# A change to a kernel

A Trainium2 kernel in raw Bass. Each change is traced through the code before it is run; then its result is given, and at the end why.

## The inputs

From the reference program:

~~~python
D_MODEL = 1024
BATCH = 1
SEQ = 128
DEPTH = 1
DEC_BATCH = 1
DEC_SEQ = 1024
PAST_LEN = 128
GRID_W = 64
H_A = 8
N_A = 64
D_A = H_A * N_A
H_B = 8
N_B = 64
D_B = H_B * N_B
LORA_W = 64
LORA_A = 64
LORA_G = 128
D_A_COLS = 3 * D_A + LORA_W + LORA_A + LORA_G
D_IN = D_A_COLS + 3 * D_B
WIN_R = 8
WIN_C = 16
N_EXPERTS = 16
EC_FACTOR = 2
D_EXPERT = 2816
RMS_EPS = 1e-6
GN_EPS = 64e-5
ATTN_SCALE = N_B ** -0.5
NEG_INF = -1e30
kernel_name = 'hybrid_rwkv7_natten_ec_diffusion_step'
_drawn_inputs = setup_inputs
def setup_inputs(seed: int = 0) -> dict:
    key = jax.random.key(seed)
    ks = jax.random.split(key, 40)
    nrm = lambda i, shape, s: jax.random.normal(ks[i], shape, jnp.float32) * s
    return {
        'x_prompt': nrm(0, (BATCH, SEQ, D_MODEL), 1.0),
        'x_sample': nrm(1, (DEC_BATCH, DEC_SEQ, D_MODEL), 1.0),
        'cache_na_k': nrm(2, (DEC_BATCH, DEPTH, PAST_LEN, H_B, N_B), 1.0),
        'cache_na_v': nrm(3, (DEC_BATCH, DEPTH, PAST_LEN, H_B, N_B), 1.0),
        'state_rwkv': nrm(4, (DEC_BATCH, DEPTH, 2, H_A, N_A, N_A), 0.5),
        'c': nrm(5, (DEC_BATCH, D_MODEL), 1.0),
        'c_ctx': nrm(6, (D_MODEL,), 1.0),
        'final_norm_g': 1.0 + nrm(7, (D_MODEL,), 0.05),
        'norm1_g': 1.0 + nrm(8, (DEPTH, D_MODEL), 0.05),
        'norm2_g': 1.0 + nrm(9, (DEPTH, D_MODEL), 0.05),
        'w_mod': nrm(10, (DEPTH, D_MODEL, 6 * D_MODEL), D_MODEL ** -0.5),
        'b_mod': nrm(11, (DEPTH, 6 * D_MODEL), 0.01),
        'w_in': nrm(12, (DEPTH, D_MODEL, D_IN), D_MODEL ** -0.5),
        'mu_prev': jax.random.uniform(ks[13], (DEPTH, D_A_COLS), jnp.float32, 0.0, 0.5),
        'mu_next': jax.random.uniform(ks[14], (DEPTH, D_A_COLS), jnp.float32, 0.0, 0.5),
        'w0': nrm(15, (DEPTH, 2, D_A), 0.5),
        'w_up': nrm(16, (DEPTH, 2, LORA_W, D_A), LORA_W ** -0.5),
        'a0': nrm(17, (DEPTH, 2, D_A), 0.5),
        'a_up': nrm(18, (DEPTH, 2, LORA_A, D_A), LORA_A ** -0.5),
        'g_up': nrm(19, (DEPTH, LORA_G, D_A), LORA_G ** -0.5),
        'k_k': 0.85 + nrm(20, (DEPTH, D_A), 0.05),
        'k_a': 1.0 + nrm(21, (DEPTH, D_A), 0.05),
        'r_k': nrm(22, (DEPTH, H_A, N_A), 0.1),
        'gn_g': 1.0 + nrm(23, (DEPTH, D_A), 0.05),
        'gn_b': nrm(24, (DEPTH, D_A), 0.01),
        'rpb': nrm(25, (DEPTH, H_B, 2 * WIN_R - 1, 2 * WIN_C - 1), 0.1),
        'w_out': nrm(26, (DEPTH, D_MODEL, D_MODEL), D_MODEL ** -0.5),
        'router': nrm(27, (DEPTH, D_MODEL, N_EXPERTS), D_MODEL ** -0.5),
        'e_gate': nrm(28, (DEPTH, N_EXPERTS, D_MODEL, D_EXPERT), D_MODEL ** -0.5),
        'e_up': nrm(29, (DEPTH, N_EXPERTS, D_MODEL, D_EXPERT), D_MODEL ** -0.5),
        'e_down': nrm(30, (DEPTH, N_EXPERTS, D_EXPERT, D_MODEL), D_EXPERT ** -0.5),
    }
def setup_inputs(seed=0):
    import zlib
    import numpy as np
    out = dict(_drawn_inputs(seed))
    spreads = {}
    factors = {'state_rwkv': 6.437, 'b_mod': 2.846, 'gn_g': 2.879, 'gn_b': 23.551, 'rpb': 3.77}
    for name, (base, spread) in spreads.items():
        noise = np.random.default_rng([zlib.crc32(name.encode()), seed]).standard_normal(out[name].shape)
        drawn = base * np.exp(spread * noise) if base else spread * noise
        out[name] = __import__('jax').numpy.asarray(drawn.astype(out[name].dtype))
    for name, factor in factors.items():
        out[name] = (out[name] * factor).astype(out[name].dtype)
    return out
~~~

## The kernel

This version passes the check below. Parts that the changes do not touch are left out, as marked.

~~~python
from contextlib import ExitStack
import concourse.bass as bass
from concourse import mybir
F32 = mybir.dt.float32
BF16 = mybir.dt.bfloat16
I32 = mybir.dt.int32
U32 = mybir.dt.uint32
ALU = mybir.AluOpType
ACT = mybir.ActivationFunctionType
AX = mybir.AxisListType
P = 128
D = 1024
KD = D // P
NS = 1024
NP = 128
NT = NS + NP
TILES = NT // P
CH = 64
CHUNKS = NT // CH
HEADS = 8
HN = 64
DA = HEADS * HN
PAIRS = HEADS // 2
# ... lines 24 to 38 left out
DECAY = 0.6065306597126334
PIECES = [(0, 512), (512, 512), (1024, 128)]
# ... lines 41 to 46 stand in the diff
        self.passed = nc.alloc_semaphore("passed")
        self.bank = [ctx.enter_context(nc.psum_tensor(f"bank{i}", [P, 512], F32)) for i in range(8)]
    def sb(self, name, shape, dt=F32, ctx=None):
        return (ctx or self.ctx).enter_context(self.nc.sbuf_tensor(name, shape, dt))
    def sem(self, name):
        self.sems.append(self.nc.alloc_semaphore(name))
        return self.sems[-1]
# ... lines 54 to 62 left out
    def __init__(self, eng, sem, chip=None):
        self.eng, self.sem, self.base, self.count, self.chip = eng, sem, 0, 0, chip
# ... lines 65 to 79 left out
def head(K, A):
    nc = K.nc
    GC = 2048
    GROUPS = 6 * D // GC
    WB = 8
    TW = 32
    CT = GC // 512
    ctx = ExitStack()
    with ctx:
        def sb(name, shape, dt=F32):
            return K.sb("h_" + name, shape, dt, ctx=ctx)
        def sem(name):
            return K.sem("h_" + name)
        vrows = sb("vrows", [V_ROWS, P])
        bias = sb("bias", [P, GROUPS, 512])
# ... lines 95 to 100 left out
        low = sb("low", [P, 2, P])
# ... lines 102 to 109 stand in the diff
        w_in = [sem(f"w_in{i}") for i in range(WB)]
# ... lines 111 to 114 left out
        slab, mm_ok, mod_ok, mt_ps, s1_ok, out_ok = (sem(n) for n in ("slab_used", "mod_mm", "mod_ok", "modT_psum",
# ... lines 116 to 121 stand in the diff
                wv = A["w_mod"].rearrange("l (k p) n -> p (l k) n", p=P)
                def slabs(first, last):
                    for n in range(first, last):
                        if n >= WB:
                            sp.wait_ge(slab, n - WB + 1)
                        g, k = divmod(n, KD)
                        sp.dma_start(wbuf[n % WB][:, :], wv[:, k, g * GC:(g + 1) * GC]).then_inc(w_in[n % WB], 16)
# ... lines 129 to 133 left out
                for j in range(CT):
# ... lines 135 to 141 stand in the diff
                        part, k = 2 * g + j // 2, 4 * (j % 2)
                        sp.dma_start(bass.AP(tensor=K.dram["mod_rows"].tensor, offset=part * 2 * D + k * 2 * P,
# ... lines 144 to 149 stand in the diff
                for col, value in ((0, EPS), (1, KK_EPS), (2, GN_EPS)):
                    pool.memset(K.eps[:, col:col + 1], value)
# ... lines 152 to 154 left out
                pool.memset(bias[:, :, :], 0.0).then_inc(bias_0, 1)
# ... lines 156 to 174 left out
            def _(act):
# ... lines 176 to 191 left out
                for i in range(TILES):
# ... lines 193 to 195 left out
                    nc.scalar.activation(K.hT[:, 4:8, i * P:(i + 1) * P],
                                         bank[1 + 2 * (i % 3)][:, :].rearrange("p (k t) -> p k t", t=P),
                                         ACT.Copy).then_inc(a_ok, 1)
                act.wait_ge(s1_ok, 1)
# ... lines 200 to 207 stand in the diff
                link = Link(dve, v_chain)
                link(V.memset(cond[:, :, :], 0.0))
                dve.wait_ge(v_t, 1)
                V.tensor_copy(K.vecT[:, :], bank[6][:, 0:V_ROWS]).then_inc(vec_ok, 1)
# ... lines 212 to 225 left out
                def biased(g):
                    dve.wait_ge(mm_ok, g + 1)
                    V.tensor_tensor(mod[:, g, :], bank[6 + g % 2][:, :], bias[:, g, :], ALU.add).then_inc(mod_ok, 1)
# ... lines 229 to 242 left out
                V.tensor_tensor(K.s1[:, :, :], K.s1[:, :, :], g, ALU.mult).then_inc(s1_ok, 1)
                dve.wait_ge(s1_ok, 1)
# ... lines 245 to 252 stand in the diff
                for h in range(2):
# ... lines 254 to 256 left out
                for lev in range(6):
                    link(V.tensor_scalar(cmp[:, :], xorf[:, :], float(2 ** (lev + 1)), None, ALU.is_lt))
                    link(V.scalar_tensor_tensor(cmp[:, :], xorf[:, :], float(2 ** lev), cmp[:, :], ALU.is_ge, ALU.mult))
                    for d in range(2):
                        for h in range(2):
                            hs = slice(h * CH, (h + 1) * CH)
# ... lines 263 to 270 stand in the diff
                pe.wait_ge(rows_in, 16 * 14)
# ... lines 272 to 284 left out
                for g in range(GROUPS):
                    if g == 2:
                        pe.wait_ge(mod_ok, 1)
                    for k in range(KD):
                        n = g * KD + k
                        pe.wait_ge(w_in[n % WB], 16 * (n // WB + 1))
                        for j in range(CT):
                            last = nc.tensor.matmul(bank[6 + g % 2][TW * j:TW * (j + 1), :], cond[:, k, :],
# ... lines 293 to 298 stand in the diff
                        pe.wait_ge(mod_ok, 1)
# ... lines 300 to 303 left out
                        pe.wait_ge(s1_ok, 1)
# ... lines 305 to 318 stand in the diff
            return K.sb("r_" + name, shape, dt, ctx=ctx)
# ... lines 320 to 336 stand in the diff
        Q, R = [QR[d][:, 0, :] for d in range(2)], [QR[d][:, 1, :] for d in range(2)]
        B, KB = ([sb(f"{n}{d}", [P, NT]) for d in range(2)] for n in "BK")
# ... lines 339 to 349 left out
        Z, U, S, SK, ST = (sb(n, [P, 2, HN]) for n in ("Z", "U", "S", "SK", "ST"))
        HS = [slice(h * HN, (h + 1) * HN) for h in range(2)]
        bank = K.bank
        def sem(name):
            return K.sem("r_" + name)
        w_in = [sem(f"w_in{i}") for i in range(2)]
        up_in, st_in = sem("up_in"), sem("state_in")
        prow_ok, rpb_in, spread_ok = sem("prow_ok"), sem("rpb_in"), sem("spread_ok")
        rawd = sem("raw_copied")
        shifted = sem("shifted")
        lora_ok = sem("lora_ok")
        v_chain = sem("dve_chain")
        piece_ok, sel_in, sel_ok = sem("piece_projected"), sem("selT_in"), sem("selT_ok")
# ... lines 363 to 369 left out
        var_ps, root_ok, prep_ok, pair_ok = sem("var_psum"), sem("root_ok"), sem("prep_ok"), sem("pair_ok")
# ... lines 371 to 385 left out
        w_in_v = A["w_in"].rearrange("l (k p) n -> p (l k) n", p=P)
# ... lines 387 to 393 left out
# ... lines 394 to 434 stand in the diff
                            sp.dma_start(wblk[i][:, :, :], w_in_v[:, :, c:c + P]).then_inc(w_in[i], 16)
                    sp.wait_ge(st_out, p + 1)
                    for d in range(2):
                        sp.dma_start(A["new_s"][0, 0, d, 2 * p:2 * p + 2, :, :]
# ... lines 439 to 446 stand in the diff
                    for c in pieces:
                        at, n = PIECES[c]
                        for kc in chunks:
                            last = nc.tensor.matmul(bank[first + c][:, 0:n], wblk[buf][:, kc, :],
                                                    K.hT[:, kc, at:at + n], start=(kc == 0), stop=(kc == KD - 1))
                        if KD - 1 in chunks:
                            last.then_inc(piece_ok, 1)
# ... lines 454 to 468 left out
                def heads_back(first):
                    for j in range(3):
                        rows = slice(32 * j, 32 * (j + 1))
# ... lines 472 to 483 stand in the diff
                        for hs in HS:
                            last = nc.tensor.matmul(bank[6][hs, d * HN:(d + 1) * HN], S[hs, d, :], K.idc[hs, :],
# ... lines 486 to 501 left out
                for p in range(PAIRS):
# ... lines 503 to 511 stand in the diff
                    project(0, 3, pieces=[0], chunks=range(4, KD))
                    project(0, 3, pieces=[1])
                    if p:
# ... lines 515 to 524 stand in the diff
                    pe.wait_ge(ag_ok, p * 2 + 1)
                    gates(1, slice(0, HN)).then_inc(wg_ps, 1)
# ... lines 527 to 540 stand in the diff
                        for hs in HS:
                            last = nc.tensor.matmul(bank[6][hs, d * HN:(d + 1) * HN], ST[hs, d, :], K.idc[hs, :],
                                                    start=True, stop=True)
                    last.then_inc(st_t, 1)
# ... lines 545 to 551 stand in the diff
                            at = piece(d, 2 * g + i)
                            for q, src in enumerate((B[d], KB[d])):
# ... lines 554 to 659 left out
                    def state_S(j):
# ... lines 661 to 674 left out
# ... lines 675 to 681 stand in the diff
# ... lines 682 to 721 left out
                        if g < GR:
                            level_Y(g, 4)
                            PV_KV(g)
# ... lines 725 to 732 stand in the diff
                    for c, (at, m) in enumerate(PIECES):
                        dst = at + SAMPLE if at < NS else PROMPT
                        last = nc.scalar.activation(raw[:, dst:dst + m], bank[first + c][:, 0:m], ACT.Copy)
                    last.then_inc(rawd, 1)
                def full(out, first, func, **kw):
                    for c, (at, m) in enumerate(PIECES):
                        last = nc.scalar.activation(out[:, at:at + m], bank[first + c][:, 0:m], func, **kw)
# ... lines 740 to 754 stand in the diff
                    return last
                def finish(p):
# ... lines 757 to 759 left out
                    nc.scalar.activation(rs[0:96, :], bank[0][0:96, 0:THIRD], ACT.Sqrt, bias=K.eps[0:96, 2:3],
                                         scale=1.0 / HN).then_inc(root_ok, 1)
                for p in range(PAIRS):
                    pv, pc = pv2[p % 2], pc2[p % 2]
                    def block_piece(i, c):
# ... lines 765 to 772 stand in the diff
                        if c == 2:
                            last.then_inc(rawd, 1)
                    def decays(d):
# ... lines 776 to 780 left out
                        nc.scalar.activation(e12[:, d, :], mid[:, d, 1, :], ACT.Exp,
                                             scale=-DECAY).then_inc(exps_ok, 1)
                    if p:
                        finish(p - 1)
# ... lines 785 to 790 stand in the diff
                    gates(aa, bias=pv[:, 8:9]).then_inc(ag_ok, 1)
                    act.wait_ge(pair_ok, p + 1)
                    act.wait_ge(ag_ok, p * 2 + 1)
# ... lines 794 to 800 stand in the diff
                      .then_inc(nroot_ok, 1)
                    act.wait_ge(wg_ps, p * 2 + 2)
                    gates(sig, bias=pv[:, 7:8]).then_inc(wg_ok, 1)
# ... lines 804 to 871 left out
            def _(pool):
                pool.memset(prow[:, :], 0.0).then_inc(prow_ok, 1)
# ... lines 874 to 880 stand in the diff
                    pool.wait_ge(aff_ok, p * 2 + 2)
                    nc.gpsimd.tensor_tensor(kds[:, :], kds[:, :], aa[:, :], ALU.add).then_inc(kds_ok, 1)
            @block.vector
# ... lines 884 to 894 stand in the diff
                    link(last)
                def neighbours(out, mp, mn):
                    for s, at, n in SEGS:
                        last = V.scalar_tensor_tensor(out[:, at:at + n], raw[:, s - 1:s - 1 + n], mp,
                                                      out[:, at:at + n], ALU.mult, ALU.add)
                    link(last)
                    for s, at, n in SEGS:
# ... lines 902 to 915 stand in the diff
                                       [:, :, p:p + 1].rearrange("p v q -> p (v q)")))
# ... lines 917 to 922 stand in the diff
                    V.tensor_copy(ST[:, :, :].rearrange("p d n -> p (d n)"), bank[6][:, 0:P]).then_inc(st_out, 1)
                    dve.wait_ge(o_ok, p * STEPS + STEPS)
                    V.tensor_tensor(t0[:, :], t0[:, :], t1[:, :], ALU.add).then_inc(y_sum, 1)
# ... lines 926 to 957 left out
                def cumulated(p, d):
# ... lines 959 to 972 left out
                    if d:
                        V.tensor_tensor(t0[:, :], t1[:, :], sig[:, :], ALU.add).then_inc(exps_in, 1)
                    else:
# ... lines 976 to 988 stand in the diff
# ... lines 989 to 991 left out
# ... lines 992 to 998 stand in the diff
# ... lines 999 to 1009 left out
# ... lines 1010 to 1016 stand in the diff
# ... lines 1017 to 1136 left out
def attention(K, A):
    nc = K.nc
    ctx = ExitStack()
# ... lines 1140 to 1153 left out
    with ctx:
        def sb(name, shape, dt=F32):
            return K.sb("t_" + name, shape, dt, ctx=ctx)
        def sem(name):
            return K.sem("t_" + name)
        wblk = K.wblk + [sb("wq", [P, KD, P])]
# ... lines 1160 to 1172 left out
        bank = K.bank
        w_in = [sem(f"w_in{i}") for i in range(3)]
        ck_in, cv_in, tab_in = sem("ckeys_in"), [sem(f"cvals_in{i}") for i in range(2)], [sem(f"tab_in{i}") for i in range(2)]
        tab_ok = sem("tab_ok")
        proj, t_ps, t_ok = sem("proj"), sem("tok_psum"), sem("tok_ok")
# ... lines 1178 to 1182 left out
        o_ps, o_ok, wo_in = sem("O_psum"), sem("O_ok"), sem("wo_in")
# ... lines 1184 to 1190 stand in the diff
            return p * per + i
        with nc.Block() as block:
# ... lines 1193 to 1267 left out
            def _(pe):
# ... lines 1269 to 1288 left out
                def token_major(p, u):
                    out = turn_bank(p, u)
                    if u == 5:
                        pe.wait_ge(k_ok, count(p, 3, 3))
                        if p == 0:
                            pe.wait_ge(t_ok, 2)
                        nc.tensor.transpose(out[:, 0:P], k[p % 2][:, NS:NT], K.ident[:, :]).then_inc(t_ps, 1)
                        return
                    pe.wait_ge(v_ok, count(p, 3, u + 1))
                    if p == 0 and u == 2:
                        pe.wait_ge(t_ok, 1)
                    for i, t in enumerate(range(4 * u, min(4 * u + 4, TILES))):
                        last = nc.tensor.transpose(out[:, i * P:(i + 1) * P], v[:, t * P:(t + 1) * P], K.ident[:, :])
                    if u == 2:
                        pe.wait_ge(ck_in, 16 * (p + 1))
                        last = nc.tensor.transpose(out[:, P:2 * P], ckrow[:, :], K.ident[:, :])
                    last.then_inc(t_ps, 1)
# ... lines 1306 to 1353 left out
                def weighted(U):
# ... lines 1355 to 1364 left out
                    for j, (at, n, vals, b) in enumerate(todo):
                        for h, hs in enumerate(HS):
# ... lines 1367 to 1376 stand in the diff
# ... lines 1377 to 1392 left out
            def _(act):
                def keys(p, c):
                    at, m = PIECES[c]
                    act.wait_ge(proj, count(p, 9, 4 + c))
                    nc.scalar.activation(k[p % 2][:, at:at + m], piece_bank(p, 3 + c)[:, 0:m], ACT.Copy).then_inc(k_ok, 1)
                def token_major(p, u):
                    act.wait_ge(t_ps, count(p, 4, TURNS.index(u) + 1))
                    src = turn_bank(p, u)
                    if u < 2:
                        nc.scalar.activation(vtok[p % 2][:, 4 * u:4 * u + 4, :].rearrange("p a b -> p (a b)"), src[:, :],
                                             ACT.Copy).then_inc(t_ok, 1)
                    elif u == 2:
                        nc.scalar.activation(vtok[p % 2][:, TILES - 1, :], src[:, 0:P], ACT.Copy)
                        nc.scalar.activation(ck[p % 2][:, :], src[:, P:2 * P], ACT.Copy).then_inc(t_ok, 1)
                    else:
                        if p:
                            act.wait_ge(kv_st, 32 * p)
                        nc.scalar.activation(kout[:, :], src[:, 0:P], ACT.Copy).then_inc(t_ok, 1)
# ... lines 1411 to 1425 left out
                def normalised(U, h):
                    i, n = 2 * (U % NU) + h, width(U)
                    act.wait_ge(r_ok, 2 * U + h + 1)
                    nc.scalar.activation(pr[U % 2][h][:, 0:n], pr[U % 2][h][:, 0:n], ACT.Copy,
                                         scale=st[:, 2, i:i + 1]).then_inc(n_ok, 1)
                def heads_out(U):
# ... lines 1432 to 1443 stand in the diff
                for h in range(2):
# ... lines 1445 to 1534 left out
def mod_row(K, part, s, n=P):
# ... lines 1536 to 1538 left out
    ctx = ExitStack()
    with ctx:
        def sb(name, shape, dt=F32):
            return K.sb("o_" + name, shape, dt, ctx=ctx)
        def sem(name):
            return K.sem("o_" + name)
# ... lines 1545 to 1550 left out
        junk = sb("junk", [P, D])
# ... lines 1552 to 1554 left out
        bank = K.bank
# ... lines 1556 to 1712 left out
    ctx = ExitStack()
# ... lines 1714 to 1757 left out
def experts(K, A):
    nc = K.nc
    ctx = ExitStack()
    DUO = 2
    ND = FB // DUO
    DEPTH = 6
# ... lines 1764 to 1766 left out
        def sb(name, shape, dt=F32):
            return K.sb("e_" + name, shape, dt, ctx=ctx)
        def sem(name):
            return K.sem("e_" + name)
# ... lines 1771 to 1784 left out
        bank = K.bank
        w_in = [sem(f"w_in{i}") for i in range(DEPTH)]
# ... lines 1787 to 2097 left out
                def scaled(e, j):
                    n = slice(j * 512, (j + 1) * 512)
                    dve.wait_ge(y_ps, 2 * e + j + 1)
                    if e and j == 0:
                        dve.wait_ge(sc, 16 * e)
                    V.scalar_tensor_tensor(ye[:, n], bank[3 + j][:, :], K.gate[:, e:e + 1], gt2[:, n], ALU.mult,
                                           ALU.mult).then_inc(s_ok, 1)
# ... lines 2105 to 2188 left out
def trunk(nc, A):
    ctx = ExitStack()
    with ctx:
        K = Chip(nc, ctx)
# ... lines 2193 to 2196 left out
        K.ident = K.sb("ident", [P, P])
        K.eps = K.sb("eps", [P, 3])
        K.vecT = K.sb("vecT", [P, V_ROWS])
        K.modT = K.sb("modT", [P, 16, 2])
        K.s1 = K.sb("s1", [P, KD, 2])
        K.affT = K.sb("affT", [NE, NT])
        K.idx = K.sb("idx", [P, NE], U32)
        K.idxp = K.sb("idxp", [CAPP, NE], U32)
        K.gate = K.sb("gate", [P, NE])
        K.gatep = K.sb("gatep", [CAPP, NE])
        K.idxq = K.sb("idxq", [P, 2], U32)
        K.gateq = K.sb("gateq", [P, 2])
        mixed = ExitStack()
        with mixed:
# ... lines 2211 to 2213 left out
            K.yA = K.sb("yA", [P, PAIRS, NT], ctx=mixed)
            K.wblk = [K.sb(f"wblk{i}", [P, KD, P], ctx=mixed) for i in range(2)]
            scan = ExitStack()
            with scan:
                K.head_ones = K.sb("head_ones", [P, P], ctx=scan)
                K.idc = K.sb("idc", [P, CH], ctx=scan)
# ... lines 2220 to 2225 stand in the diff
                K.next_stage()
# ... lines 2227 to 2240 left out
def kernel(**inputs):
# ... lines 2242 to 2245 left out
    arrays, A = {}, {}
    for name in _INS:
        a = np.ascontiguousarray(inputs[name])
        arrays["in_" + name] = a
        A[name] = nc.dram_tensor("in_" + name, a.shape, mybir.dt.from_np(a.dtype), kind="ExternalInput").ap()
    for name, shape in _OUTS:
        A[name] = nc.dram_tensor("out_" + name, shape, F32, kind="ExternalOutput").ap()
# ... lines 2253 to 2255 left out
~~~

## The check

Each version is built for the chip and then run in the instruction-level simulator with its race detector on. The run must end, and the outputs must be finite and agree with the reference within bounds. A version can fail by a data race, a semaphore race, a deadlock, NaN or inf, wrong values, a read of memory that it has not written, or a refusal by the build. The simulator fills memory that was never written with NaN and refuses most reads of bytes that still belong to an earlier tile.

## Change 1, to the kernel above

~~~diff
--- before.py
+++ after.py
@@ -41,6 +41,9 @@
 V_MUP, V_MUN, V_W0, V_A0, V_KK, V_KA, V_RK, V_GG, V_GB = 0, 12, 24, 32, 40, 44, 48, 52, 56
 V_MUPL, V_MUNL, V_C, V_G1, V_ROWS = 60, 62, 64, 80, 88
 SH1, SC1, GT1, SH2, SC2, GT2 = range(6)
+RAW_WIDTH, SAMPLE, PROMPT = NT + 3, 1, NS + 2
+SEGS = ((SAMPLE, 0, NS), (PROMPT, NS, NP))
+BLK = 3 * PAIRS
 class Chip:
     def __init__(self, nc, ctx):
         self.nc, self.ctx, self.dram, self.sems = nc, ctx, {}, []
@@ -102,8 +105,8 @@
         tri = sb("tri", [P, 2, 2, P], BF16)
         cmp = sb("cmp", [P, P])
         xt = [sb(f"x{i}", [P, D]) for i in range(TILES)]
-        xn = [sb(f"xn{i}", [P, D]) for i in range(2)]
-        junk = [sb(f"junk{i}", [P, D]) for i in range(2)]
+        spare = K.yA[:, :, :].rearrange("p a b -> p (a b)")
+        xn, junk = ([spare[:, (2 * j + i) * D:(2 * j + i + 1) * D] for i in range(2)] for j in range(2))
         ss = sb("ss", [P, 4, TILES])
         bank = K.bank
         rows_in, bias_in, bias_0 = sem("rows_in"), sem("bias_in"), sem("bias_zeroed")
@@ -116,6 +119,11 @@
                                                                       "scales_ok", "rows_stored"))
         sq_ok, ms_ok, rt_ok, rc_ok, xn_ok = (sem(n) for n in ("sumsq", "meansq", "root", "recip", "xn_ok"))
         t_ok, d_ok, a_ok = sem("transposed"), sem("dve_half"), sem("act_half")
+        hd_ok, ha_ok = sem("h_scaled_dve"), sem("h_scaled_act")
+        wl_in, up_in, wk_in = [sem(f"low_rank_in{i}") for i in range(2)], sem("up_in"), sem("keys_in")
+        low_ps, raw_ok, zero_ok, shift_ok, tanh_ok = (sem(n) for n in ("low_rank_psum", "low_rank_raw", "raw_zeroed",
+                                                                       "low_rank_shifted", "tanh_ok"))
+        KORDER = [k // 2 + 4 * (k % 2) for k in range(KD)]
         with nc.Block() as block:
             @block.sync
             def _(sp):
@@ -135,7 +143,18 @@
                     sp.dma_start(bias[TW * j:TW * j + 2, :, :],
                                  bass.AP(tensor=A["b_mod"].tensor, offset=j * 512, ap=[[0, 2], [GC, GROUPS], [1, 512]]))\
                       .then_inc(bias_in, 16)
-                slabs(KD, GROUPS * KD)
+                w_in_v = A["w_in"].rearrange("l (k p) n -> p (l k) n", p=P)
+                for i in range(2):
+                    c = (BLK + i) * P
+                    sp.dma_start(K.wblk[i][:, :, :], w_in_v[:, :, c:c + P]).then_inc(wl_in[i], 16)
+                for d in range(2):
+                    sp.dma_start(K.wup[d][0:HN, :], A["w_up"][0, d, :, 0:P]).then_inc(up_in, 16)
+                    sp.dma_start(K.wup[d][HN:P, :], A["a_up"][0, d, :, 0:P]).then_inc(up_in, 16)
+                sp.dma_start(K.gup[:, :], A["g_up"][0, :, 0:P]).then_inc(up_in, 16)
+                slabs(KD, GROUPS * KD - 2)
+                sp.wait_ge(low_ps, 1)
+                sp.dma_start(K.wblk[0][:, :, :], w_in_v[:, :, DA:DA + P]).then_inc(wk_in, 16)
+                slabs(GROUPS * KD - 2, GROUPS * KD)
                 for g in range(GROUPS):
                     sp.wait_ge(mod_ok, g + 1)
                     for j in range(CT):
@@ -144,6 +163,8 @@
                                              ap=[[P, 2], [2 * P, 4], [1, P]]),
                                      mod[TW * j:TW * j + 2, g, :].rearrange("s (k p) -> s k p", p=P)).then_inc(out_ok, 16)
                 sp.wait_ge(out_ok, 16 * GROUPS * CT)
+                sp.wait_ge(up_in, 16 * 5)
+                sp.wait_ge(wk_in, 16)
             @block.gpsimd
             def _(pool):
                 link = Link(pool, g_chain)
@@ -200,8 +221,17 @@
                 act.wait_ge(a_ok, TILES)
                 for k in range(4, 8):
                     for s, at, n in ((0, 0, NS), (1, NS, NP)):
-                        nc.scalar.activation(K.hT[:, k, at:at + n], K.hT[:, k, at:at + n], ACT.Identity,
-                                             scale=K.s1[:, k, s:s + 1], bias=K.modT[:, SH1 * 8 + k, s:s + 1])
+                        last = nc.scalar.activation(K.hT[:, k, at:at + n], K.hT[:, k, at:at + n], ACT.Identity,
+                                                    scale=K.s1[:, k, s:s + 1], bias=K.modT[:, SH1 * 8 + k, s:s + 1])
+                    last.then_inc(ha_ok, 1)
+                act.wait_ge(zero_ok, 1)
+                act.wait_ge(low_ps, 1)
+                for c, (at, m) in enumerate(PIECES):
+                    to = at + SAMPLE if at < NS else PROMPT
+                    last = nc.scalar.activation(K.raw[:, to:to + m], bank[c][:, 0:m], ACT.Copy)
+                last.then_inc(raw_ok, 1)
+                act.wait_ge(shift_ok, 1)
+                nc.scalar.activation(K.lora[0:HN, :], K.lora[0:HN, :], ACT.Tanh).then_inc(tanh_ok, 1)
             @block.vector
             def _(dve):
                 V = nc.vector
@@ -245,8 +275,9 @@
                 dve.wait_ge(d_ok, TILES)
                 for k in range(4):
                     for s, at, n in ((0, 0, NS), (1, NS, NP)):
-                        V.tensor_scalar(K.hT[:, k, at:at + n], K.hT[:, k, at:at + n], K.s1[:, k, s:s + 1],
-                                        K.modT[:, SH1 * 8 + k, s:s + 1], ALU.mult, ALU.add)
+                        last = V.tensor_scalar(K.hT[:, k, at:at + n], K.hT[:, k, at:at + n], K.s1[:, k, s:s + 1],
+                                               K.modT[:, SH1 * 8 + k, s:s + 1], ALU.mult, ALU.add)
+                    last.then_inc(hd_ok, 1)
                 dve.wait_ge(consts, 1)
                 link(V.tensor_tensor(xori[:, :], rowi[:, :], coli[:, :], ALU.bitwise_xor))
                 link(V.tensor_copy(xorf[:, :], xori[:, :]))
@@ -263,8 +294,21 @@
                             last = V.scalar_tensor_tensor(K.level[hs, d, lev, :], cmp[hs, hs], -1.0, low[hs, d, hs],
                                                           ALU.mult, ALU.mult)
                     link(last)
-                    if lev == 3:
-                        biased(1)
+                V.memset(K.raw[:, :], 0.0).then_inc(zero_ok, 1)
+                link(V.tensor_tensor(K.lc[:, :], K.vecT[:, V_MUPL:V_MUPL + 2], K.vecT[:, V_MUNL:V_MUNL + 2], ALU.add))
+                link(V.tensor_scalar(K.lc[:, :], K.lc[:, :], -1.0, 1.0, ALU.mult, ALU.add))
+                biased(1)
+                dve.wait_ge(raw_ok, 1)
+                for s, at, n in SEGS:
+                    last = V.tensor_scalar(K.lora[:, at:at + n], K.raw[:, s:s + n], K.lc[:, 0:1], None, ALU.mult)
+                link(last)
+                for way, col in ((-1, V_MUPL), (1, V_MUNL)):
+                    for s, at, n in SEGS:
+                        last = V.scalar_tensor_tensor(K.lora[:, at:at + n], K.raw[:, s + way:s + way + n],
+                                                      K.vecT[:, col:col + 1], K.lora[:, at:at + n], ALU.mult, ALU.add)
+                    if way < 0:
+                        link(last)
+                last.then_inc(shift_ok, 1)
                 biased(2)
             @block.tensor
             def _(pe):
@@ -293,6 +337,17 @@
                                                     wbuf[n % WB][:, j * 512:(j + 1) * 512],
                                                     start=(k == 0), stop=(k == KD - 1))
                         last.then_inc(slab, 1)
+                        if g:
+                            kc = KORDER[k]
+                            if k == 0:
+                                pe.wait_ge(wl_in[g - 1], 16)
+                            if g == 1:
+                                pe.wait_ge(hd_ok if kc < 4 else ha_ok, kc % 4 + 1)
+                            for c, (at, n) in enumerate(PIECES):
+                                last = nc.tensor.matmul(bank[3 * (g - 1) + c][:, 0:n], K.wblk[g - 1][:, kc, :],
+                                                        K.hT[:, kc, at:at + n], start=(k == 0), stop=(k == KD - 1))
+                            if k == KD - 1:
+                                last.then_inc(low_ps, 1)
                     pe.wait_ge(slab, (g + 1) * KD)
                     pe.sem_inc(mm_ok, 1)
                     if g == 0:
@@ -305,14 +360,11 @@
 def rwkv(K, A):
     nc = K.nc
     ctx = ExitStack()
-    PW = NT + 3
-    SAMPLE, PROMPT = 1, NS + 2
     LV = 5
     GR = TILES
     STEPS = 2 * GR
     LAST = 2 * (GR - 1) - 1
     ORDER = (1, 0, 2)
-    BLK = 3 * PAIRS
     THIRD, DUP = NT // 3, 16
     with ctx:
         def sb(name, shape, dt=F32):
@@ -320,17 +372,13 @@
         HD, TABW = HEADS * (2 * WR - 1), P
         wblk = K.wblk
         prow = sb("prow", [HD, TABW])
-        lora = sb("lora", [P, NT])
+        lora, raw, wup, gup = K.lora, K.raw, K.wup, K.gup
         sigg = sb("sigg", [P, NT])
-        wup = [sb(f"wup{d}", [P, P]) for d in range(2)]
-        gup = sb("gup", [P, P])
         pv2 = [sb(f"pairvec{i}", [P, 15]) for i in range(2)]
         pc2 = [sb(f"pairconst{i}", [P, 6]) for i in range(2)]
         selT = sb("selT", [P, P])
         rs = sb("rs", [P, THIRD])
         gate = sb("gate", [P, NT])
-        lc = sb("loraconst", [P, 2])
-        raw = sb("raw", [P, PW])
         r, k, v, kk, kds, t0, t1, sig, aa = (sb(n, [P, NT]) for n in
                                              ("r", "k", "v", "kk", "kds", "t0", "t1", "sig", "aa"))
         QR = [sb(f"QR{d}", [P, 2, NT]) for d in range(2)]
@@ -394,41 +442,41 @@
         with nc.Block() as block:
             @block.sync
             def _(sp):
-                for i in range(2):
-                    c = (BLK + i) * P
-                    sp.dma_start(wblk[i][:, :, :], w_in_v[:, :, c:c + P]).then_inc(w_in[i], 16)
+                def gate_weights(p):
+                    for d in range(2):
+                        sp.dma_start(wup[d][0:HN, :], A["w_up"][0, d, :, p * P:(p + 1) * P]).then_inc(up_in, 16)
+                        sp.dma_start(wup[d][HN:P, :], A["a_up"][0, d, :, p * P:(p + 1) * P]).then_inc(up_in, 16)
+                    sp.dma_start(gup[:, :], A["g_up"][0, :, p * P:(p + 1) * P]).then_inc(up_in, 16)
+                def gate_weights(p):
+                    for d in range(2):
+                        sp.dma_start(wup[d][0:HN, :], A["w_up"][0, d, :, p * P:(p + 1) * P]).then_inc(up_in, 16)
+                        sp.dma_start(wup[d][HN:P, :], A["a_up"][0, d, :, p * P:(p + 1) * P]).then_inc(up_in, 16)
+                    sp.dma_start(gup[:, :], A["g_up"][0, :, p * P:(p + 1) * P]).then_inc(up_in, 16)
+                def receptance_weights(p):
+                    sp.dma_start(wblk[1][:, :, :], w_in_v[:, :, p * P:(p + 1) * P]).then_inc(w_in[1], 16)
+                receptance_weights(0)
+                for j in range(3):
+                    sp.dma_start(selT[32 * j:32 * (j + 1), :], K.head_ones[HN - DUP:HN + DUP, :]).then_inc(sel_in, 16)
                 sp.wait_ge(prow_ok, 1)
                 sp.dma_start(prow[:, 48:48 + 2 * WC - 1],
                              A["rpb"].rearrange("l h a b -> (l h a) b")).then_inc(rpb_in, 16)
-                sp.wait_ge(piece_ok, 3)
-                sp.dma_start(wblk[0][:, :, :], w_in_v[:, :, DA:DA + P]).then_inc(w_in[0], 16)
                 sp.wait_ge(rpb_in, 16)
                 sp.dma_start(bass.AP(tensor=K.dram["spread"].tensor, offset=0,
                                      ap=[[TABW, HD], [HD * TABW, GRID], [1, TABW]]),
                              prow[:, :].unsqueeze(1).broadcast_to([HD, GRID, TABW])).then_inc(spread_ok, 16)
-                for j in range(3):
-                    sp.dma_start(selT[32 * j:32 * (j + 1), :], K.head_ones[HN - DUP:HN + DUP, :]).then_inc(sel_in, 16)
-                def loads(p):
-                    sp.dma_start(wblk[1][:, :, :], w_in_v[:, :, p * P:(p + 1) * P]).then_inc(w_in[1], 16)
-                    for d in range(2):
-                        sp.dma_start(wup[d][0:HN, :], A["w_up"][0, d, :, p * P:(p + 1) * P]).then_inc(up_in, 16)
-                        sp.dma_start(wup[d][HN:P, :], A["a_up"][0, d, :, p * P:(p + 1) * P]).then_inc(up_in, 16)
-                    sp.dma_start(gup[:, :], A["g_up"][0, :, p * P:(p + 1) * P]).then_inc(up_in, 16)
-                sp.wait_ge(pair_ok, 1)
-                sp.wait_ge(piece_ok, 6)
-                loads(0)
                 for p in range(PAIRS):
                     for d in range(2):
                         sp.dma_start(ST[:, d, :], A["state_rwkv"][0, 0, d, 2 * p:2 * p + 2, :, :]
                                      .rearrange("a v k -> (a v) k")).then_inc(st_in, 16)
+                    sp.wait_ge(piece_ok, 3 * (p * 3 + 1))
+                    sp.dma_start(wblk[0][:, :, :], w_in_v[:, :, p * P + 2 * DA:p * P + 2 * DA + P]).then_inc(w_in[0], 16)
                     sp.wait_ge(piece_ok, 3 * (p * 3 + 3))
-                    sp.dma_start(wblk[0][:, :, :], w_in_v[:, :, p * P + 2 * DA:p * P + 2 * DA + P]).then_inc(w_in[0], 16)
-                    sp.wait_ge(piece_ok, 3 * (p * 3 + 5))
                     if p + 1 < PAIRS:
                         sp.dma_start(wblk[0][:, :, :], w_in_v[:, :, p * P + DA + P:p * P + DA + 2 * P])\
                           .then_inc(w_in[0], 16)
                         sp.wait_ge(gate_ps, p + 1)
-                        loads(p + 1)
+                        receptance_weights(p + 1)
+                        gate_weights(p + 1)
                     else:
                         for i in range(2):
                             c = ACOLS + (2 - i) * DA
@@ -439,8 +487,8 @@
                                      .rearrange("a v k -> (a v) k"), ST[:, d, :]).then_inc(st_st, 16)
                     sp.wait_ge(st_st, p * 32 + 32)
                 sp.wait_ge(spread_ok, 16)
-                sp.wait_ge(w_in[0], 16 * (2 * PAIRS + 2))
-                sp.wait_ge(w_in[1], 16 * (PAIRS + 2))
+                sp.wait_ge(w_in[0], 16 * (2 * PAIRS))
+                sp.wait_ge(w_in[1], 16 * (PAIRS + 1))
             @block.tensor
             def _(pe):
                 def project(buf, first, pieces=range(3), chunks=range(KD)):
@@ -472,12 +520,7 @@
                         last = nc.tensor.matmul(bank[first + j][:, 0:THIRD], selT[rows, :], rs[rows, :],
                                                 start=True, stop=True)
                     return last
-                for i in range(2):
-                    pe.wait_ge(w_in[i], 16)
-                    project(i, 3 * i)
-                pe.wait_ge(rawd, 2)
-                pe.wait_ge(lora_ok, 2)
-                pe.wait_ge(sel_ok, 1)
+                pe.wait_ge(rawd, 1)
                 def finish_first(p):
                     pe.wait_ge(s_ok, p * (STEPS + 1) + STEPS + 1)
                     for d in range(2):
@@ -503,9 +546,11 @@
                     if p:
                         finish_first(p - 1)
                         pe.wait_ge(st_out, p)
-                    pe.wait_ge(up_in, p * 80 + 80)
+                    if p:
+                        pe.wait_ge(up_in, p * 80)
                     gates(0, slice(0, HN)).then_inc(wg_ps, 1)
-                    pe.wait_ge(w_in[0], p * 32 + 32)
+                    if p:
+                        pe.wait_ge(w_in[0], p * 32)
                     project(0, 3, pieces=[0], chunks=range(0, 4))
                     if p:
                         finish_var(p - 1)
@@ -515,10 +560,10 @@
                         finish_back(p - 1)
                     pe.wait_ge(wg_ok, p * 2 + 1)
                     project(0, 3, pieces=[2])
-                    pe.wait_ge(rawd, p * 3 + 3)
+                    pe.wait_ge(rawd, p * 3 + 2)
                     gates(0, slice(HN, P)).then_inc(ag_ps, 1)
                     pe.wait_ge(pair_ok, p + 1)
-                    pe.wait_ge(w_in[1], p * 16 + 32)
+                    pe.wait_ge(w_in[1], p * 16 + 16)
                     project(1, 0, pieces=[0])
                     pe.wait_ge(sq_ok, p + 1)
                     head_sums(kk, 3).then_inc(norm_ps, 1)
@@ -527,14 +572,18 @@
                     project(1, 0, pieces=[1])
                     pe.wait_ge(nrs_ok, p + 1)
                     pe.wait_ge(wg_ok, p * 2 + 2)
+                    if p == 0:
+                        pe.wait_ge(sel_ok, 1)
                     heads_back(3).then_inc(nback_ps, 1)
                     project(1, 0, pieces=[2])
                     pe.wait_ge(kk_ok, p + 1)
                     gates(1, slice(HN, P)).then_inc(ag_ps, 1)
-                    pe.wait_ge(rawd, p * 3 + 4)
-                    pe.wait_ge(w_in[0], p * 32 + 48)
+                    pe.wait_ge(rawd, p * 3 + 3)
+                    pe.wait_ge(w_in[0], p * 32 + 16)
                     project(0, 0, pieces=[0])
                     pe.wait_ge(ag_ok, p * 2 + 2)
+                    if p == 0:
+                        pe.wait_ge(lora_ok, 1)
                     full(gup[:, :], sigg, 3).then_inc(gate_ps, 1)
                     pe.wait_ge(st_in, p * 32 + 32)
                     for d in range(2):
@@ -545,7 +594,7 @@
                     project(0, 0, pieces=[1, 2])
                     pe.wait_ge(prep_ok, p + 1)
                     pe.wait_ge(rq_ok, p * 2 + 2)
-                    pe.wait_ge(rawd, p * 3 + 5)
+                    pe.wait_ge(rawd, p * 3 + 4)
                     pe.wait_ge(gate_ok, p + 1)
                     def M_products(g, d):
                         for i in range(2):
@@ -675,7 +724,7 @@
                         last.then_inc(ops, 1)
                     for d in range(2):
                         M_products(0, d)
-                    pe.wait_ge(shifted, p * 3 + 6)
+                    pe.wait_ge(shifted, p * 3 + 4)
                     v_major()
                     pe.wait_ge(v_ok, p * 3 + 2)
                     for g in range(GR + 1):
@@ -725,8 +774,13 @@
                             level_X(g, 5)
                             level_Y(g, 5)
                 finish_first(PAIRS - 1)
+                pe.wait_ge(w_in[0], 16 * (2 * PAIRS))
+                project(0, 3, pieces=[0], chunks=range(0, 6))
                 finish_var(PAIRS - 1)
+                project(0, 3, pieces=[0], chunks=range(6, KD))
+                project(0, 3, pieces=[1])
                 finish_back(PAIRS - 1)
+                project(0, 3, pieces=[2])
             @block.scalar
             def _(act):
                 def copy_raw(first):
@@ -740,15 +794,7 @@
                     return last
                 def flat(ap):
                     return ap.rearrange("p a b -> p (a b)")
-                act.wait_ge(shifted, 1)
-                act.wait_ge(piece_ok, 3)
-                copy_raw(0)
-                act.wait_ge(shifted, 2)
-                nc.scalar.activation(lora[0:HN, :], lora[0:HN, :], ACT.Tanh).then_inc(lora_ok, 1)
-                act.wait_ge(piece_ok, 6)
                 copy_raw(3)
-                act.wait_ge(shifted, 3)
-                nc.scalar.activation(sigg[:, :], sigg[:, :], ACT.Sigmoid).then_inc(lora_ok, 1)
                 def gates(out, **kw):
                     for b, col, (at, n) in ((6, 0, PIECES[0]), (7, 0, PIECES[1]), (5, 2 * P, PIECES[2])):
                         last = nc.scalar.activation(out[:, at:at + n], bank[b][:, col:col + n], ACT.Sigmoid, **kw)
@@ -765,8 +811,8 @@
                         first, out, j = (3, 0, 0)[i], (k, r, v)[i], ORDER[i]
                         at, m = PIECES[c]
                         if c == 0:
-                            act.wait_ge(shifted, p * 3 + (3 + i))
-                        act.wait_ge(piece_ok, 3 * (p * 3 + 2 + i) + c + 1)
+                            act.wait_ge(shifted, p * 3 + (1 + i))
+                        act.wait_ge(piece_ok, 3 * (p * 3 + i) + c + 1)
                         nc.scalar.activation(out[:, at:at + m], bank[first + c][:, 0:m], ACT.Copy, scale=pc[:, j:j + 1])
                         dst = at + SAMPLE if at < NS else PROMPT
                         last = nc.scalar.activation(raw[:, dst:dst + m], bank[first + c][:, 0:m], ACT.Copy)
@@ -785,6 +831,9 @@
                     act.wait_ge(pv_ok, p + 1)
                     act.wait_ge(wg_ps, p * 2 + 1)
                     gates(sig, bias=pv[:, 6:7]).then_inc(wg_ok, 1)
+                    if p == 0:
+                        act.wait_ge(shifted, 1)
+                        nc.scalar.activation(sigg[:, :], sigg[:, :], ACT.Sigmoid).then_inc(lora_ok, 1)
                     for c in range(3):
                         block_piece(0, c)
                     act.wait_ge(ag_ps, p * 2 + 1)
@@ -794,7 +843,7 @@
                     nc.scalar.activation(kds[:, :], aa[:, :], ACT.Identity, scale=pv[:, 11:12],
                                          bias=pc[:, 3:4]).then_inc(aff_ok, 1)
                     decays(0)
-                    act.wait_ge(shifted, p * 3 + 4)
+                    act.wait_ge(shifted, p * 3 + 2)
                     nc.scalar.activation(kk[:, :], k[:, :], ACT.Square, scale=pv[:, 10:11]).then_inc(sq_ok, 1)
                     act.wait_ge(norm_ps, p + 1)
                     nc.scalar.activation(rs[0:96, :], bank[3][0:96, 0:THIRD], ACT.Sqrt, bias=K.eps[0:96, 1:2])\
@@ -874,7 +923,7 @@
                 for p in range(PAIRS):
                     for d in range(2):
                         pool.wait_ge(exps_ok, p * 2 + (d + 1))
-                        pool.wait_ge(shifted, p * 3 + 5)
+                        pool.wait_ge(shifted, p * 3 + 3)
                         pool.wait_ge(kk_ok, p + 1)
                         nc.gpsimd.tensor_tensor(Q[d][:, :], Q[d][:, :], kk[:, :], ALU.mult)
                         nc.gpsimd.tensor_tensor(R[d][:, :], R[d][:, :], r[:, :], ALU.mult).then_inc(rq_ok, 1)
@@ -884,11 +933,7 @@
             def _(dve):
                 link = Link(dve, v_chain)
                 V = nc.vector
-                V.memset(raw[:, :], 0.0).then_inc(shifted, 1)
-                V.memset(ST[:, :, :], 0.0).then_inc(pair_ok, 1)
-                link(V.tensor_tensor(lc[:, :], K.vecT[:, V_MUPL:V_MUPL + 2], K.vecT[:, V_MUNL:V_MUNL + 2], ALU.add))
-                link(V.tensor_scalar(lc[:, :], lc[:, :], -1.0, 1.0, ALU.mult, ALU.add))
-                SEGS = ((SAMPLE, 0, NS), (PROMPT, NS, NP))
+                dve.sem_inc(pair_ok, 1)
                 def scaled(out, c0):
                     for s, at, n in SEGS:
                         last = V.tensor_scalar(out[:, at:at + n], raw[:, s:s + n], c0, None, ALU.mult)
@@ -902,14 +947,6 @@
                         last = V.scalar_tensor_tensor(out[:, at:at + n], raw[:, s + 1:s + 1 + n], mn,
                                                       out[:, at:at + n], ALU.mult, ALU.add)
                     last.then_inc(shifted, 1)
-                for i, out in enumerate((lora, sigg)):
-                    dve.wait_ge(rawd, i + 1)
-                    scaled(out, lc[:, i:i + 1])
-                    neighbours(out, K.vecT[:, V_MUPL + i:V_MUPL + i + 1], K.vecT[:, V_MUNL + i:V_MUNL + i + 1])
-                dve.wait_ge(sel_in, 48)
-                V.tensor_scalar(selT[0:96, :], selT[0:96, :], 1.0 / DUP, None, ALU.mult).then_inc(sel_ok, 1)
-                tot = lambda ap, at: ap[:, :].rearrange("p (c t) -> p c t", t=CH)[:, :, at:at + 1]
-                wide = lambda ap: ap[:, :].rearrange("p (c t) -> p c t", t=CH)
                 def constants(p):
                     pv, pc = pv2[p % 2], pc2[p % 2]
                     link(V.tensor_copy(pv[:, :], K.vecT[:, 0:60].rearrange("p (v q) -> p v q", q=PAIRS)
@@ -917,6 +954,14 @@
                     link(V.tensor_tensor(pc[:, 0:3], pv[:, 0:3], pv[:, 3:6], ALU.add))
                     V.tensor_scalar(pc[:, 0:3], pc[:, 0:3], -1.0, 1.0, ALU.mult, ALU.add)
                     V.tensor_scalar(pc[:, 3:4], pv[:, 11:12], -1.0, 1.0, ALU.mult, ALU.add).then_inc(pv_ok, 1)
+                constants(0)
+                dve.wait_ge(rawd, 1)
+                scaled(sigg, K.lc[:, 1:2])
+                neighbours(sigg, K.vecT[:, V_MUPL + 1:V_MUPL + 2], K.vecT[:, V_MUNL + 1:V_MUNL + 2])
+                dve.wait_ge(sel_in, 48)
+                V.tensor_scalar(selT[0:96, :], selT[0:96, :], 1.0 / DUP, None, ALU.mult).then_inc(sel_ok, 1)
+                tot = lambda ap, at: ap[:, :].rearrange("p (c t) -> p c t", t=CH)[:, :, at:at + 1]
+                wide = lambda ap: ap[:, :].rearrange("p (c t) -> p c t", t=CH)
                 def finish(p):
                     pv = pv2[p % 2]
                     dve.wait_ge(st_t, p * 2 + 2)
@@ -976,13 +1021,12 @@
                         link(V.tensor_tensor(wide(t0), wide(t0), mid[:, d, 0, :].unsqueeze(2).broadcast_to([P, CHUNKS, CH]),
                                              ALU.subtract))
                         V.tensor_tensor(t1[:, :], t0[:, :], sig[:, :], ALU.subtract).then_inc(exps_in, 1)
-                constants(0)
                 cumulated_scan(0, 0)
                 for p in range(PAIRS):
                     pv, pc = pv2[p % 2], pc2[p % 2]
                     def block(i, out):
                         j = ORDER[i]
-                        dve.wait_ge(rawd, p * 3 + (3 + i))
+                        dve.wait_ge(rawd, p * 3 + (2 + i))
                         neighbours(out, pv[:, j:j + 1], pv[:, 3 + j:4 + j])
                     def products(d):
                         dve.wait_ge(exps_ok, p * 2 + (d + 1))
@@ -992,7 +1036,7 @@
                     dve.wait_ge(pair_ok, p + 1)
                     cumulated(p, 0)
                     block(0, k)
-                    dve.wait_ge(shifted, p * 3 + 4)
+                    dve.wait_ge(shifted, p * 3 + 2)
                     products(0)
                     dve.wait_ge(aff_ok, p * 2 + 1)
                     V.tensor_tensor(KB[0][:, :], KB[0][:, :], kds[:, :], ALU.mult)
@@ -1010,7 +1054,7 @@
                     dve.wait_ge(aa_used, p * 2 + 1)
                     link(V.tensor_tensor(B[0][:, :], B[0][:, :], kk[:, :], ALU.mult))
                     block(1, r)
-                    dve.wait_ge(shifted, p * 3 + 5)
+                    dve.wait_ge(shifted, p * 3 + 3)
                     products(1)
                     dve.wait_ge(aa_used, p * 2 + 2)
                     V.tensor_tensor(B[1][:, :], B[1][:, :], kk[:, :], ALU.mult)
@@ -1184,7 +1228,7 @@
         w_in_v = A["w_in"].rearrange("l (k p) n -> p (l k) n", p=P)
         L = HD * TABW
         def piece_bank(p, n):
-            return bank[(0, 1, 2, 3, 4, 5, 0, 1, 2)[n]] if p == 0 else bank[7]
+            return bank[(3, 4, 5, 0, 1, 2, 3, 4, 5)[n]] if p == 0 else bank[7]
         def turn_bank(p, u):
             return bank[6] if p == 0 and u in (1, 5) else bank[7]
         def count(p, per, i):
@@ -1367,10 +1411,11 @@
                             last = nc.tensor.matmul(bank[6][hs, 0:P], vals[:, hs], pt[h][0:n, b, :],
                                                     start=(j == 0), stop=(j == len(todo) - 1))
                     last.then_inc(o_ps, 1)
-                for n in range(9):
+                pe.sem_inc(proj, 3)
+                for n in range(3, 9):
                     piece(0, n, range(KD))
-                    if n in (1, 2, 3):
-                        token_major(0, n - 1)
+                    if n in (3, 4, 5):
+                        token_major(0, n - 3)
                     if n == 6:
                         token_major(0, 5)
                 scores(0)
@@ -1432,12 +1477,9 @@
                     p, u = divmod(U, NU)
                     act.wait_ge(o_ps, U + 1)
                     nc.scalar.activation(K.yB[:, p, u * P:(u + 1) * P], bank[6][:, 0:P], ACT.Copy).then_inc(o_ok, 1)
-                token_major(0, 0)
-                token_major(0, 1)
-                keys(0, 0)
-                token_major(0, 2)
-                keys(0, 1)
-                keys(0, 2)
+                for c in range(3):
+                    token_major(0, c)
+                    keys(0, c)
                 token_major(0, 5)
                 for h in range(2):
                     exponentials(0, h)
@@ -2220,6 +2262,11 @@
                 K.causal = K.sb("causal", [P, 2, 2, CH], BF16, ctx=scan)
                 K.level = K.sb("level", [P, 2, 6, CH], BF16, ctx=scan)
                 K.scan_keep = K.sb("scan_keep", [P, NT], BF16, ctx=scan)
+                K.raw = K.sb("raw", [P, RAW_WIDTH], ctx=scan)
+                K.lora = K.sb("lora", [P, NT], ctx=scan)
+                K.lc = K.sb("loraconst", [P, 2], ctx=scan)
+                K.wup = [K.sb(f"wup{d}", [P, P], ctx=scan) for d in range(2)]
+                K.gup = K.sb("gup", [P, P], ctx=scan)
                 head(K, A)
                 K.next_stage()
                 rwkv(K, A)
~~~

### Trace

1. The diff, in order.
- Constants `RAW_WIDTH, SAMPLE, PROMPT`, `SEGS`, `BLK` become global.
- `head`: `xn` and `junk` become slices of `K.yA`. There are new semaphores and `KORDER`. SP loads `K.wblk`, `K.wup`, `K.gup`, and later the first key block. ACT and DVE count their hT chunks. The low-rank shift and tanh run in `head`. PE interleaves low-rank matmuls into groups 1 and 2 (banks 0-2 and 3-5).
- `rwkv`: its own `lora`, `raw`, `wup`, `gup`, `lc` go. SP loads are reordered. Counts of `piece_ok`, `rawd`, `shifted`, `w_in`, `up_in` move. The `ST` memset goes. PE projects attention's V at its end (banks 3-5).
- `attention`: `piece_bank` is permuted, PE starts at n = 3, and ACT's order changes.
- `trunk`: six allocations are added to `scan`.

2. Space and views. `K.yA` holds 4*1152 = 4608 floats per partition, and the four slices end at 4096. `head` gains 1155+1152+2+384 = 2693 floats (10,772 B) and loses four 4096 B tiles, so it shrinks. `rwkv` only moves tiles. Closed.

3. `head` SP: can `sp.wait_ge(low_ps, 1)` starve PE? Slabs 8 to 21 are issued first. Group 1 uses n = 8..15, and `low_ps` reaches 1 at g=1, k=7. Slab 21 needs `slab` >= 14, which group 1 supplies. Slabs 22 and 23 follow. No cycle. The key block overwrites `K.wblk[0]` only after the matmul that incremented `low_ps`. MATMULs complete in order (the Trainium skill, TensorE page), so its readers are done. `up_in` gets five DMAs and the wait is 80; `wk_in` is waited at 16.

4. PE inputs at g=1. KORDER is 0,4,1,5,2,6,3,7. At k=0 PE waits `hd_ok` 1, at k=1 `ha_ok` 1, at k=7 `ha_ok` 4. Each increment follows both segments of its chunk on a FIFO engine. `wl_in[0]` is awaited. g=2 needs no new hT wait, because g=1 waited for all eight. `start=(k == 0)` fits the order, because k and not kc drives it.

5. PSUM at g=1: banks 0, 1, 2 are written at k=0 after only `hd_ok >= 1`. DVE waits `d_ok, TILES` before that increment, so DVE's tile copies are finished. ACT's copies read `bank[1 + 2 * (i % 3)]`: bank 1 for i = 0, 3, 6. Is the i=6 read (`a_ok` = 7) ordered before PE's bank 1 write? `ha_ok` is awaited only at k=1. PE's waits on `a_ok` around the transposes are in left-out lines (272-284). The printed lines neither supply nor deny that order. In time, the eight 1 MiB slabs of group 0 and the s1 work lie in between. This remains an open risk, not a shown fault. Banks 3 and 5 are written in g=2, after ACT's `ha_ok` 4.

6. Low-rank shift. DVE zeroes `K.raw` (`zero_ok`), ACT waits `zero_ok` and `low_ps` 1, then writes columns 1..1024 and 1026..1153, leaving 0, 1025, 1154 at zero. DVE waits `raw_ok`, scales, links, adds the previous neighbour, links, adds the next, and increments `shift_ok`. ACT's tanh waits on it. `lc` is linked before use.

7. `biased(1)` moved: it waits `mm_ok` 2, which needs group 1, which needs `hd_ok` and `ha_ok`. Both precede it: DVE issued its own earlier, and ACT needs only `s1_ok`. Group 2 writes bank 6, guarded by `mod_ok` 1. No deadlock.

8. Stage edge. `low_ps` 2 is never waited, and `rwkv`'s ACT runs `copy_raw(3)` at once on banks 3-5. The order must come from the `Block` end and `next_stage`, whose lines are not printed. The old final hT writes on ACT had no increment either, yet PE read hT in the next stage, so the boundary must cover completed compute for the given version to hold. The same boundary covers these matmuls.

9. `rwkv` counts. `rawd`: `copy_raw(3)` 1, then k, r, v of pair p give 3p+2, 3p+3, 3p+4; PE and DVE wait on those. `shifted`: sigg 1, then 3p+2, 3p+3, 3p+4. ACT's `block_piece` waits 3p+1+i, so `raw` is not overwritten early. `piece_ok`: k of pair 0 gives 1..3, and the wait is 3*(3p+i)+c+1. For p=3, v: 34..36, and SP's last wait is 36. All match in the printed lines.

10. `w_in[0]`: v(0) 16, k(1) 32, v(1) 48, ..., v(3) 112, attention V 128. PE waits p*32 for k, p*32+16 for v, and 128 at the end. `w_in[1]`: r(p) gives 16(p+1), attention K 80 = 16*(PAIRS+1). Each load into `wblk[0]` follows the `piece_ok` of its last reader; r(p+1) follows 9(p+1). `up_in` at p=1 waits 80, and the five loads were issued after `gate_ps`, which follows every `wup` read on PE. The duplicate `gate_weights` definition is identical and harmless.

11. Removed waits. `sel_ok` now comes before the first `heads_back(3)`. `lora_ok` 1 now comes before `full(gup[:, :], sigg, 3)`. `pv_ok` precedes ACT's gates. Sigmoid of sigg waits `shifted` 1, which depends only on `rawd` 1. The `ST` memset is gone, but both `ST[:, d, :]` halves are fully loaded and PE waits `st_in` 32. `dve.sem_inc(pair_ok, 1)` keeps the count. `selT` reads `head_ones`, written in the prior stage.

12. PE's final projection. `finish_first(3)` waits the last `s_ok`, then bank 3 is written. In the loop `st_out` also came first; here it does not. Which scan reads touch banks 3 and 4 last is in left-out lines (804-871, 1017-1136). `finish_back` lies before piece [2] here as in the loop, where bank 5 still held the gate products until `wg_ok`, so `finish_back` cannot write bank 5. ACT's finish reads bank 0. No clash is shown.

13. Attention. `wblk[0]` holds columns ACOLS+2*DA (V) and `wblk[1]` K. V pieces lie in 3, 4, 5, which `piece_bank(0, 0..2)` returns. `pe.sem_inc(proj, 3)` releases readers of data finished before the stage edge. K goes to 0, 1, 2, and n=6 reuses bank 3, the bank of n=0, just as bank 0 was reused before. ACT's order is token 0, key 0, token 1, key 1, token 2, key 2, then token 5. PE issues piece 3, turn 0, piece 4, turn 1, piece 5, turn 2, piece 6, turn 5. Turn 2 needs `t_ok` 1, and turn 5 needs `t_ok` 2 and all keys. ACT's needs come earlier each time. No cycle. The banks of `scores(0)` are left out.

14. Weighing. Every printed count and hand-over matches, and no wrong value or deadlock was found. The riskiest new access is PE's bank 1 write at g=1, k=0 against ACT's i=6 copy; only the later `ha_ok` wait is visible, so a race is the likeliest failure. No printed line establishes it, since the `a_ok` waits on PE are left out. For the low-rank data itself `pe.wait_ge(hd_ok if kc < 4 else ha_ok, kc % 4 + 1)` closes the access. The forecast is a pass, with a data race as the main alternative.

Verdict before the run: it passes the check (chance of passing: 62 in 100).

### Result

The version passed the check. It also gave the right result on a Trainium2 chip.

## Why change 1 passed

A near version failed with a data race:

~~~text
RaceCondition: Single-core race (core 0)
WRITE(r_ST) without proper synchronization with prior op WRITE(r_ST) which is DVE instruction #105, but this WRITE is only synchronized with DVE instructions through #104. The current op is SDMA packets on HWDGE queue of SP (qSPDynamicHW) engines 0,1,2,3,4,5,6,7,8,9,10,11,12,13,14,15 (#63 on engine 0).
Prior Instruction I-11896 : DVE Memset out=[dt.float32@r_ST_set:[[128, 128], [1, 128]]] mode=Const constant=0  update:S[r_pair_ok]++1
[cut]
~~~

From that version to this one:

~~~diff
--- before.py
+++ after.py
@@ -934,5 +934,5 @@
                 link = Link(dve, v_chain)
                 V = nc.vector
-                V.memset(ST[:, :, :], 0.0).then_inc(pair_ok, 1)
+                dve.sem_inc(pair_ok, 1)
                 def scaled(out, c0):
                     for s, at, n in SEGS:
~~~

The easiest place to break is the first load of `ST`. The old SP stream ran `sp.wait_ge(pair_ok, 1)` before the loop that loads the state, and `V.memset(ST[:, :, :], 0.0).then_inc(pair_ok, 1)` was what that wait ordered. The change drops the wait. At p = 0 SP now waits only on `prow_ok` (from Pool) and `rpb_in` (its own DMA) before `sp.dma_start(ST[:, d, :], ...)`. What keeps this right is `dve.sem_inc(pair_ok, 1)` in place of the memset: `ST` has no DVE writer before the load, and the count of `pair_ok` is unchanged. The zeros were not needed. The two DMAs fill both halves, and PE waits for `st_in`. For later pairs `sp.wait_ge(st_st, p * 32 + 32)` holds the reload.

The near version differs in that one line. Its message names exactly this pair: an SP DMA writing `r_ST` against the DVE Memset I-11896, ordered only through DVE instruction #104 while the memset is #105. The rule, two writes to one tile with no wait between them, comes from the message. In that version a memset landing last would erase loaded state; whether it can on a chip is not run.

The trace in hindsight. The forecast was right. Steps 3, 4, 6, 7 and 9 to 11 carried it by recounting the semaphores that moved. Step 11 closes `ST` by the full load and the kept `pair_ok` count, both true, but never mentions that `sp.wait_ge(pair_ok, 1)` left SP. That missing wait is why the memset had to go. Step 14 names the bank 1 write at g = 1, k = 0 as the riskiest access. Steps 5, 8, 12 and 13 rested partly on left-out lines: the `a_ok` waits on PE, the stage boundary, the last scan reads of banks 3 and 4, the banks of `scores(0)`. The clean check settles those doubts for the simulator, and the chip run gave the right result.

To carry over. When a reordered queue loses a wait before a load, list every earlier read and write of the destination on other engines. Each must be removed or ordered by another wait or by an all-engine barrier such as the one at the stage edge, even a memset whose value the load replaces.
